# A change to a kernel

A Trainium2 kernel in raw Bass. Each change is traced through the code before it is run; then its result is given, and at the end why.

## The inputs

From the reference program:

~~~python
D_MODEL = 1024
BATCH = 1
SEQ = 512
DEPTH = 1
D_HEAD = 64
NSA_HEADS = 8
NSA_KV_HEADS = 2
NSA_GROUP = NSA_HEADS // NSA_KV_HEADS
D_NSA = NSA_HEADS * D_HEAD
D_KV = NSA_KV_HEADS * D_HEAD
N_BRANCH = 3
N_GATES = NSA_HEADS * N_BRANCH
CMP_BLOCK = 32
CMP_STRIDE = 16
CMP_HIDDEN = 256
SEL_BLOCK = 64
SEL_TOPK = 16
WINDOW = 512
Q_BLOCK = 64
GMLP_GROUPS = 8
GMLP_GROUP_DIM = 64
D_GMLP = GMLP_GROUPS * GMLP_GROUP_DIM
CHUNK = 128
D_MIX = D_NSA + D_GMLP
D_PROJ = D_NSA + 6 * D_KV + N_GATES + 2 * D_GMLP
SPLITS = (D_NSA, D_NSA + D_KV, D_NSA + 2 * D_KV, D_NSA + 3 * D_KV, D_NSA + 4 * D_KV, D_NSA + 5 * D_KV, D_NSA + 6 * D_KV, D_NSA + 6 * D_KV + N_GATES)
REL_BUCKETS = 32
REL_MAX_DIST = 128
D_FF = 2816
CONV_WIDTH = 3
EPS = 1e-6
NEG_INF = -1e30
FORCED_SCORE = 1e4
_first_inputs = first_inputs
_narrow_inputs = first_inputs
DEPTH_2 = 2
CHUNK_2 = 64
Q_BLOCK_2 = 128
ROPE_THETA = 10000.0
RMS_EPS = 1e-6
A_HEADS = D_MODEL // 128
A_HEAD_DIM = 64
IDX_HEADS = 8
def setup_inputs(seed=0):
    out = dict(first_inputs(seed))
    for name, value in second_inputs(seed + 1).items():
        if name != "x":
            out[name + "_2"] = value
    for name, value in third_inputs(seed + 2).items():
        if name != "x":
            out[name + "_3"] = value
    return out
def setup_inputs(seed=0):
    import zlib
    import numpy as np
    out = dict(_drawn_inputs(seed))
    spreads = {}
    factors = {'cmp_b1_k': 3.767, 'k_norm_cmp': 2.838}
    for name, (base, spread) in spreads.items():
        noise = np.random.default_rng([zlib.crc32(name.encode()), seed]).standard_normal(out[name].shape)
        drawn = base * np.exp(spread * noise) if base else spread * noise
        out[name] = jnp.asarray(drawn.astype(out[name].dtype))
    for name, factor in factors.items():
        out[name] = (out[name] * factor).astype(out[name].dtype)
    return out
~~~

## The kernel

This version passes the check below. Parts that the changes do not touch are left out, as marked.

~~~python
import math
from contextlib import ExitStack, contextmanager
import numpy as np
import concourse.bass as bass
from concourse import mybir
from concourse.alu_op_type import AluOpType as ALU
F32 = mybir.dt.float32
ACT = mybir.ActivationFunctionType
AX_X = mybir.AxisListType.X
P = 128
T = 512
TT = T // P
# ... lines 13 to 26 left out
RING_AT = H_AT + 2 * KD * T
# ... lines 28 to 30 left out
WORK_AT = CONST_AT + CONST_WORDS
# ... lines 32 to 45 left out
        self.psum = nc.alloc_psum_tensor("psum", [P, BANKS, BANK], F32)
# ... lines 47 to 95 left out
    def __init__(self, engine, sem, base=0):
        self.engine, self.sem, self.base, self.n = engine, sem, base, 0
# ... lines 98 to 107 left out
    engine.nop(nofuse=True)
def pairs(n):
    return n // 2, n % 2
def norm_stage(core, ones, gain, out=None, following=None):
# ... lines 112 to 118 left out
    with stage(nc, *UNIT_SEMS, "squared_act", "squared_dve", "summed", "warm", "mean_ready", "root_ready",
               "inverted", "normed", "rounded", "rests", starts=UNIT_STARTS) as (block, *sems):
        squared_act, squared_dve, summed, warm, mean_ready, root_ready, inverted, normed, rounded, rests = sems[8:]
        def rest(engine, k):
            engine.wait_ge(rounded, k + 1)
            engine.tensor_tensor(core.h_lo[:, k, :], whole[:, k, :], core.h_hi[:, k, :].bitcast(F32),
                                 ALU.subtract).then_inc(rests, 1)
# ... lines 126 to 129 left out
        def _(act):
# ... lines 131 to 136 left out
            for k in range(KD if out is None else 0):
                act.wait_ge(normed, k + 1)
                nc.scalar.activation(core.h_hi[:, k, :], whole[:, k, :], ACT.Copy).then_inc(rounded, 1)
# ... lines 140 to 172 left out
def round_unit(core, act, sems, c, half, per, a=1, n=UNIT):
# ... lines 174 to 176 left out
    hi = core.w_hi[:, half, :].rearrange("p (a b) -> p a b", a=a)[:, :, 0:n]
    core.nc.scalar.activation(hi, core.raw(half, a)[:, :, 0:n], ACT.Copy).then_inc(rounded[half], 1)
def rest_unit(core, dve, sems, c, half, a=1, n=UNIT):
    rounded, split = sems[2:4], sems[4:6]
    dve.wait_ge(rounded[half], c + 1)
    hi, lo = (w[:, half, :].rearrange("p (a b) -> p a b", a=a)[:, :, 0:n] for w in (core.w_hi, core.w_lo))
    core.nc.vector.tensor_tensor(lo, core.raw(half, a)[:, :, 0:n], hi.bitcast(F32), ALU.subtract
                                 ).then_inc(split[half], 1)
def load_following(core, sp, sems, following, done):
    for half, (a, src) in enumerate(following or ()):
        load_unit(core, sp, sems, done[half], half, a, src)
    for half in range(2 if following else 0):
# ... lines 189 to 191 left out
        a, src = following[0]
# ... lines 193 to 195 left out
        a, src = following[0]
# ... lines 197 to 205 left out
        starts.update(loaded0=16, loaded1=16)
    if prepared == SPLIT:
        starts.update(rounded0=1, split0=2)
# ... lines 209 to 216 left out
def walk(engine, n, visit, ahead=None, first=None):
# ... lines 218 to 233 left out
    nc.tensor.matmul(bank, l_hi, r_hi, start=start, stop=False)
    nc.tensor.matmul(bank, l_hi, r_lo, start=False, stop=False)
    return nc.tensor.matmul(bank, l_lo, r_hi, start=False, stop=stop)
def seen(core, half, a, k, lo, hi):
    b = UNIT // a
    return [w[:, half, k * b + lo:k * b + hi] for w in (core.w_hi, core.w_lo)]
def project(core, weight, cols, dst, func, conv=None, to_tokens=False, prepared=0, following=None):
# ... lines 241 to 331 left out
def rows_product(core, src, tiles, weight, finish, prepared=0, following=None, loads=(), add=None):
    nc = core.nc
    units = tiles // 2
# ... lines 335 to 338 left out
    with stage(nc, *UNIT_SEMS, "source_rounded", "banks_full", "finished", "extra_in", "added",
# ... lines 340 to 378 left out
        def _(act):
            def split(c, j):
                for half in halves(c):
                    hold(act, used[half], c + 1)
                    nc.scalar.activation(core.s_hi[:, half, :, :], src[:, bass.ds(4 * c + 2 * half, 2), :],
                                         ACT.Copy).then_inc(source_rounded, 1)
# ... lines 385 to 390 left out
        def _(dve):
            def split(c, j):
                for half in halves(c):
                    dve.wait_ge(source_rounded, 2 * c + half + 1)
                    source_rest = nc.vector.tensor_tensor(
                        core.s_lo[:, half, :, :], src[:, bass.ds(4 * c + 2 * half, 2), :],
                        core.s_hi[:, half, :, :].bitcast(F32), ALU.subtract)
# ... lines 398 to 412 left out
DH = 64
LAYERS_2 = 2
A_HEADS, IDX_HEADS, IDX_DIM, B_HEADS = 8, 8, 32, 4
# ... lines 416 to 429 left out
CT = CHUNK_COLS // P
class Ring:
    SEMS = ("loaded0", "loaded1", "rounded0", "rounded1", "split0", "split1", "used0", "used1")
    STARTS = {"split0": 1, "split1": 1, "used0": 1, "used1": 1}
    def __init__(self, core, sems, ready=0, turn=0):
        self.core = core
        self.loaded, self.rounded, self.split, self.used = sems[0:2], sems[2:4], sems[4:6], sems[6:8]
        self.units, self.uses, self.turn, self.ready = [0, 0], [0, 0], turn, ready
    def take(self, counts, uses):
        return Units(self, counts, uses)
class Units:
    def __init__(self, ring, counts, uses):
        self.ring, self.core = ring, ring.core
# ... lines 443 to 446 left out
        for half, s in enumerate(self.slots):
# ... lines 448 to 454 left out
    def round(self, act, c, half, per, a=1, n=UNIT):
# ... lines 456 to 458 left out
        hi = self.core.w_hi[:, s, :].rearrange("p (a b) -> p a b", a=a)[:, :, 0:n]
        self.core.nc.scalar.activation(hi, self.core.raw(s, a)[:, :, 0:n], ACT.Copy).then_inc(r.rounded[s], 1)
    def rest(self, dve, c, half, a=1, n=UNIT):
        s, r = self.slots[half], self.ring
        dve.wait_ge(r.rounded[s], self.at[half] + c + 1)
        hi, lo = (w[:, s, :].rearrange("p (a b) -> p a b", a=a)[:, :, 0:n] for w in (self.core.w_hi, self.core.w_lo))
        self.core.nc.vector.tensor_tensor(lo, self.core.raw(s, a)[:, :, 0:n], hi.bitcast(F32), ALU.subtract
# ... lines 466 to 473 left out
    def seen(self, half, a, k, lo, hi):
        return seen(self.core, self.slots[half], a, k, lo, hi)
    def used(self, ins, half):
        ins.then_inc(self.ring.used[self.slots[half]], 1)
class Rows:
    SEMS = ("source_rounded",)
    FIRST = (4, 5, 6, 7, 0, 1, 2, 3)
    def __init__(self, ring, src, tiles, weight, sems, source_ready=None, banks_free=None):
        self.core, self.src, self.weight = ring.core, src, weight
# ... lines 483 to 486 left out
        self.units = ring.take(counts, [counts[h] + (KD - 1 if h == last else 0) for h in range(2)])
# ... lines 488 to 506 left out
        core, units = self.core, self.units
# ... lines 508 to 521 left out
    def split_source(self, act, c, half):
# ... lines 523 to 527 left out
        self.core.nc.scalar.activation(self.core.s_hi[:, s, :, :], self.src[:, bass.ds(4 * c + 2 * half, 2), :], ACT.Copy
                                       ).then_inc(self.source_rounded, 1)
    def source_rest(self, dve, c, half):
        s = self.units.slots[half]
        dve.wait_ge(self.source_rounded, 2 * c + half + 1)
        return self.core.nc.vector.tensor_tensor(
            self.core.s_lo[:, s, :, :], self.src[:, bass.ds(4 * c + 2 * half, 2), :],
            self.core.s_hi[:, s, :, :].bitcast(F32), ALU.subtract)
# ... lines 536 to 562 left out
        c, half = self.last
        self.units.wait_used(engine, half, c + m + 1)
class Norm:
    SEMS = ("residual", "gained", "rested", "squared", "summed", "sum_ready", "mean_ready", "root_ready", "inverted")
    def __init__(self, core, ones, rows, gain, by_token, sems):
        self.core, self.ones, self.rows, self.gain, self.by_token = core, ones, rows, gain, by_token is not None
# ... lines 569 to 577 left out
    def gain_up(self, act, k):
        act.wait_ge(self.residual, k + 1)
        self.core.nc.scalar.activation(self.core.h_hi[:, k, :], self.core.x[:, k, :], ACT.Copy,
                                       scale=self.gain[:, k:k + 1]).then_inc(self.gained, 1)
    def rest(self, dve, k):
        dve.wait_ge(self.gained, k + 1)
        self.core.nc.vector.scalar_tensor_tensor(
            out=self.core.h_lo[:, k, :], in0=self.core.x[:, k, :], scalar=self.gain[:, k:k + 1],
            in1=self.core.h_hi[:, k, :].bitcast(F32), op0=ALU.mult, op1=ALU.subtract).then_inc(self.rested, 1)
# ... lines 587 to 637 left out
class Gated:
    SEMS = ("scaled", "silus", "made", "biased", "convolved", "conv_steps")
    STARTS = {"made": CT + 1}
    def __init__(self, ring, norm, gate_w, up_w, hidden, conv, sems):
        self.core, self.norm, self.weights, self.hidden = ring.core, norm, (gate_w, up_w), hidden
        self.taps, self.width, self.bias = conv if conv else (None, 0, None)
        self.conv = conv
        self.units = ring.take((FF_CHUNKS,) * 2, (CT * FF_CHUNKS,) * 2)
# ... lines 646 to 655 left out
        core = self.core
# ... lines 657 to 659 left out
        norm, units = self.norm, self.units
# ... lines 661 to 708 left out
        nc, scratch, width, units = self.core.nc, self.scratch, self.width, self.units
# ... lines 710 to 746 left out
        units, norm = self.units, self.norm
# ... lines 748 to 761 left out
        units, norm = self.units, self.norm
# ... lines 763 to 787 left out
class Tokens:
    SEMS = ("stored",)
    def __init__(self, ring, norm, weight, dst, sems):
        self.core, self.norm, self.weight, self.dst = ring.core, norm, weight, dst
        n = len(CHUNKS_2)
        self.units = ring.take((n, n), (n, 4 * n))
# ... lines 794 to 802 left out
        core, n = self.core, CHUNKS_2[c][1]
# ... lines 804 to 807 left out
        norm, units = self.norm, self.units
# ... lines 809 to 845 left out
    def store(self, act, c, m):
# ... lines 847 to 850 left out
        to, bank = self.dst[:, m, at:at + n], self.bank(c, m)
# ... lines 852 to 855 left out
        self.core.nc.scalar.activation(to, bank, ACT.Copy, scale=self.norm.stat[:, m:m + 1]).then_inc(self.stored, 1)
# ... lines 857 to 882 left out
class Select:
    SEMS = ("flipped", "rounded", "rested", "doubled", "dotted", "relued", "weighed", "scaled", "masked", "picked", "dve_steps", "pool_steps")
    STARTS = {"picked": 3}
# ... lines 886 to 890 left out
    def __init__(self, core, picker, pr, stored, rope, chunk_mask, ident, sems):
        self.core, self.picker, self.pr, self.stored, self.rope = core, picker, pr, stored, rope
        self.chunk_mask, self.ident = chunk_mask, ident
        (self.flipped, self.rounded, self.rested, self.doubled, self.dotted, self.relued, self.weighed, self.scaled, self.masked, self.picked,
# ... lines 895 to 904 left out
    def parts(self, n):
        hi, twice, lo = (self.qT[IDX_DIM * r:IDX_DIM * (r + 1), n, :] for r in range(3))
        return (hi, twice, lo) if n < IDX_HEADS else (hi, lo, twice)
# ... lines 908 to 910 left out
        core, nc = self.core, self.core.nc
# ... lines 912 to 931 left out
    def on_scalar(self, act, s, m):
        core, nc = self.core, self.core.nc
        for n in self.flips_at(s, m):
            act.wait_ge(self.flipped, n + 1)
            nc.scalar.activation(self.parts(n)[0], core.bank(6 + n % 2)[0:IDX_DIM, :], ACT.Copy).then_inc(self.rounded, 1)
        for n in self.jobs_at(s, m):
            nk = P * (self.JOBS[n][0] + 1)
            act.wait_ge(self.dotted, n + 1)
            if n >= 4:
                act.wait_ge(self.weighed, n - 3)
            nc.scalar.activation(self.relu[:, n % 4, 0:nk], core.bank(6 + n % 2)[:, 0:nk], ACT.Relu
                                 ).then_inc(self.relued, 1)
    def on_vector(self, dve, s):
# ... lines 945 to 957 left out
        for m in range(4):
            for n in self.flips_at(s, m):
                hi, twice, lo = self.parts(n)
                dve.wait_ge(self.rounded, n + 1)
                nc.vector.tensor_tensor(lo, self.core.bank(6 + n % 2)[0:IDX_DIM, :], hi.bitcast(F32), ALU.subtract
# ... lines 963 to 968 left out
    def weigh(self, dve, n):
# ... lines 970 to 974 left out
        if h == 0:
            nc.vector.tensor_scalar(acc, relu, weight, None, ALU.mult).then_inc(self.weighed, 1)
        else:
            dve.wait_ge(self.weighed, n)
            nc.vector.scalar_tensor_tensor(out=acc, in0=relu, scalar=weight, in1=acc,
                                           op0=ALU.mult, op1=ALU.add).then_inc(self.weighed, 1)
        if h == IDX_HEADS - 1:
            dve.wait_ge(self.weighed, n + 1)
            last = acc[:, nk - P:nk]
            nc.vector.tensor_tensor(last, last, self.chunk_mask, ALU.add).then_inc(self.masked, 1)
    def on_pool(self, pool):
        for n in range(IDX_HEADS + 1):
            hi, twice, lo = self.parts(n)
            pool.wait_ge(self.rounded, n + 1)
            self.core.nc.gpsimd.tensor_copy(twice, hi).then_inc(self.doubled, 1)
# ... lines 990 to 994 left out
def dense_chain(core, ones, src, out_w, gain, gate, up, down, conv=None, after=None, prepared=LOADED):
    nc = core.nc
    hidden = core.work(0, KF, T)
    parts = [("ring", Ring.SEMS, Ring.STARTS), ("out", Rows.SEMS, {}), ("norm", Norm.SEMS, {}),
             ("gated", Gated.SEMS, Gated.STARTS), ("down", Rows.SEMS, {})]
    if after:
        parts += [("norm2", Norm.SEMS, {}), ("proj", Tokens.SEMS, {}), ("select", Select.SEMS, Select.STARTS)]
    names = [f"{part}_{n}" for part, sems, _ in parts for n in sems]
    starts = {f"{part}_{n}": v for part, _, own in parts for n, v in own.items()}
    starts.update(ring_loaded0=16, ring_loaded1=16, ring_rounded0=int(prepared == SPLIT))
    with stage(nc, *names, "added", starts=starts) as (block, *all_sems):
        named = dict(zip(names, all_sems))
        added = all_sems[-1]
        own = lambda part, sems: [named[f"{part}_{n}"] for n in sems]
        ring = Ring(core, own("ring", Ring.SEMS), ready=prepared)
        rows_out = Rows(ring, src, KD, out_w, own("out", Rows.SEMS))
        norm = Norm(core, ones, rows_out, gain, None, own("norm", Norm.SEMS))
        gated = Gated(ring, norm, gate, up, hidden, conv, own("gated", Gated.SEMS))
        rows_down = Rows(ring, hidden, KF, down, own("down", Rows.SEMS), gated.hidden_ready, gated.banks_free)
        if after:
            gain2, weight, dst, stats, picker, rope, chunk_mask, ident = after
            norm2 = Norm(core, ones, rows_down, gain2, stats, own("norm2", Norm.SEMS))
            proj = Tokens(ring, norm2, weight, dst, own("proj", Tokens.SEMS))
            select = Select(core, picker, dst, proj.stored, rope, chunk_mask, ident, own("select", Select.SEMS))
# ... lines 1019 to 1060 left out
def flip(core, jobs, ident, following=None, loaded=False, writes=()):
    nc = core.nc
    with stage(nc, "turned", "stored_act", "stored_dve", "written", *UNIT_SEMS,
# ... lines 1064 to 1095 left out
        def _(act):
            if loaded:
                round_following(core, act, sems, following, 0, 1)
            store(act, 0, lambda to, what, scale: nc.scalar.activation(to, what, ACT.Copy, scale=scale))
# ... lines 1100 to 1106 left out
def flip_split(core, jobs, ident, doubled=()):
    nc = core.nc
    with stage(nc, "turned", "rounded", "rested", "copied") as (block, turned, rounded, rested, copied):
        @block.sync
        def _(sp):
            for n, hi, lo in doubled:
                sp.wait_ge(rounded, n)
                sp.dma_start(hi[DH:P].bitcast(F32), hi[0:DH].bitcast(F32)).then_inc(copied, 16)
                sp.wait_ge(rested, n)
                sp.dma_start(lo[DH:P].bitcast(F32), lo[0:DH].bitcast(F32)).then_inc(copied, 16)
            if doubled:
                sp.wait_ge(copied, 32 * len(doubled))
        def bank_of(n, hi):
            c, w = hi.shape
            return core.bank(n % BANKS)[0:c, 0:w]
        @block.tensor
        def _(pe):
            for n, (sources, hi, lo, scale) in enumerate(jobs):
                if n >= BANKS:
                    pe.wait_ge(rested, n - BANKS + 1)
                at, c = 0, hi.shape[0]
# ... lines 1128 to 1133 left out
        def _(act):
            for n, (sources, hi, lo, scale) in enumerate(jobs):
                act.wait_ge(turned, n + 1)
                nc.scalar.activation(hi, bank_of(n, hi), ACT.Copy, scale=1.0 if scale is None else scale
                                     ).then_inc(rounded, 1)
        @block.vector
        def _(dve):
            for n, (sources, hi, lo, scale) in enumerate(jobs):
                dve.wait_ge(rounded, n + 1)
                if scale is None:
                    nc.vector.tensor_tensor(lo, bank_of(n, hi), hi.bitcast(F32), ALU.subtract).then_inc(rested, 1)
                else:
                    nc.vector.scalar_tensor_tensor(out=lo, in0=bank_of(n, hi), scalar=scale, in1=hi.bitcast(F32),
                                                   op0=ALU.mult, op1=ALU.subtract).then_inc(rested, 1)
def attend(core, scratch_at, ident, units, q_of, k_of, v_of, v_jobs, bias_of, out_of, width, scale,
# ... lines 1149 to 1162 left out
    with stage(nc, "v_cleared", "v_ready", "scored", "biased", "exp_done", "turned", "stored_act", "stored_dve",
               "weighed", "inverted", "gated", "out_done", "added", "other_steps",
               starts={"other_steps": started}) as (
            block, v_cleared, v_ready, scored, biased, exp_done, turned, stored_act, stored_dve,
            weighed, inverted, gated, out_done, added, other_steps):
# ... lines 1168 to 1173 left out
        def store(engine, n, put):
            engine.wait_ge(turned, n + 1)
            if n >= DEPTH:
                engine.wait_ge(weighed, n - DEPTH + 1)
# ... lines 1178 to 1180 left out
        def _(pool):
# ... lines 1182 to 1185 left out
            if add_of:
                for g in range(groups):
                    pool.wait_ge(out_done, g + 1)
# ... lines 1189 to 1191 left out
        def _(pe):
            for n in range(steps + 3):
                if n < steps:
# ... lines 1195 to 1197 left out
                    k_hi, k_lo = k_of(u, nk)
                    q = q_of(u)[:, t * P:(t + 1) * P]
                    nc.tensor.matmul(core.bank(n % DEPTH)[:, 0:nk], q, k_hi, start=True, stop=False)
                    nc.tensor.matmul(core.bank(n % DEPTH)[:, 0:nk], q, k_lo, start=False, stop=True).then_inc(scored, 1)
# ... lines 1202 to 1209 left out
                if n >= 3:
# ... lines 1211 to 1216 left out
                    if g >= 2:
                        pe.wait_ge(out_done, g - 1)
# ... lines 1219 to 1222 left out
                    mm.then_inc(weighed, 1)
        @block.vector
        def _(dve):
            def finish(g):
                bank = core.bank(6 + g % 2).rearrange("p (t w) -> p t w", t=per_bank)
                f = factors[:, g % 2, 0:per_bank].unsqueeze(2)
                dve.wait_ge(weighed, per_bank * (g + 1))
# ... lines 1230 to 1236 left out
                nc.vector.tensor_tensor(out_of(g), bank[:, :, 0:width], f.broadcast_to([P, per_bank, width]), ALU.mult
                                        ).then_inc(out_done, 1)
# ... lines 1239 to 1265 left out
def attend_layer(core, scratch_at, ident, pr, q_at, k_at, q_split, k_hi, k_lo, v_of, bias_of, out_of, width, scale, dve_from,
                 beside):
# ... lines 1268 to 1271 left out
    units = A_HEADS
# ... lines 1273 to 1287 left out
    def split_after(n):
        j = early + n // 2
        return j if n % 2 and j < splits else None
    def parts(j):
        u = j // 2
        bank = split_bank(j)
        if j % 2:
# ... lines 1295 to 1303 stand in the diff
            by = [sum(by_dve(m) == who for m in range(n + 1)) for who in (False, True)]
            if by_dve(n):
                engine.wait_ge(stored_dve, by[1])
            else:
                engine.wait_ge(stored_act, by[0])
        def store(engine, n, put):
            engine.wait_ge(turned, n + 1)
            if n >= DEPTH:
                engine.wait_ge(weighed, n - DEPTH + 1)
            kw = keys(n)
# ... lines 1314 to 1328 stand in the diff
            beside.on_pool(pool)
        @block.tensor
        def _(pe):
            def split(j):
                u = j // 2
                if j >= 3:
                    pe.wait_ge(rested, last_on_bank(j) + 1)
                for t in range(TT):
                    at = (k_at, q_at)[j % 2] + DH * u
                    mm = nc.tensor.transpose(split_bank(j)[0:DH, t * P:(t + 1) * P], pr[:, t, at:at + DH], ident)
                mm.then_inc(split_turned, 1)
            for j in range(early):
                split(j)
            for n in range(steps + 3):
                if n < steps:
# ... lines 1344 to 1350 stand in the diff
                    nc.tensor.matmul(core.bank(n % DEPTH)[:, 0:nk], q, k_hi[:, u, 0:nk], start=True, stop=False)
                    nc.tensor.matmul(core.bank(n % DEPTH)[:, 0:nk], q, k_lo[:, u, 0:nk], start=False, stop=True
                                     ).then_inc(scored, 1)
                if 2 <= n < steps + 2:
                    s = n - 2
                    pe.wait_ge(exp_done, s + 1)
                    if s >= 2:
# ... lines 1358 to 1361 left out
                if n >= 3:
# ... lines 1363 to 1366 left out
                    if s == 0:
                        beside.wait_ones(pe)
                        pe.wait_ge(rested, early)
                    if g >= 2:
                        pe.wait_ge(out_done, g - 1)
                    for c in range(t + 1):
                        mm = nc.tensor.matmul(core.bank(6 + g % 2)[:, at:at + columns],
                                              pt[:, s % DEPTH, c * P:(c + 1) * P], v_of(u, c, columns),
                                              start=(c == 0), stop=(c == t))
                    mm.then_inc(weighed, 1)
                if split_after(n):
                    split(split_after(n))
        @block.vector
        def _(dve):
            def rest(j):
# ... lines 1382 to 1386 stand in the diff
                f = factors[:, g % 2, 0:per_bank].unsqueeze(2)
                dve.wait_ge(weighed, per_bank * (g + 1))
                nc.vector.reciprocal(f, bank[:, :, width:width + 1]).then_inc(inverted, 1)
                dve.wait_ge(inverted, g + 1)
                nc.vector.tensor_tensor(out_of(g), bank[:, :, 0:width], f.broadcast_to([P, per_bank, width]), ALU.mult
                                        ).then_inc(out_done, 1)
            for j in range(early):
                rest(j)
            for n in range(steps + 4):
                if n < steps:
                    u, t, nk = n // TT, n % TT, keys(n)
                    dve.wait_ge(scored, n + 1)
                    if n == 0:
                        beside.wait_bias(dve)
# ... lines 1401 to 1405 left out
                    beside.on_vector(dve, n)
                if n and split_after(n - 1):
                    rest(split_after(n - 1))
                if 2 <= n < steps + 2 and by_dve(n - 2):
                    store(dve, n - 2, nc.vector.tensor_copy).then_inc(stored_dve, 1)
                if n >= 4 and (n - 4) % per_bank == per_bank - 1:
                    finish((n - 4) // per_bank)
        @block.scalar
        def _(act):
            def rounding(j):
# ... lines 1416 to 1420 stand in the diff
            for n in range(steps + 2):
                if n >= 2 and not by_dve(n - 2):
                    store(act, n - 2, nc.scalar.copy).then_inc(stored_act, 1)
                if n < steps:
                    nk = keys(n)
                    act.wait_ge(biased, n + 1)
                    if n >= DEPTH:
                        act.wait_ge(turned, n - DEPTH + 1)
                    nc.scalar.activation(pb[:, n % DEPTH, 0:nk], sb[:, n % DEPTH, 0:nk], ACT.Exp, scale=-1.0,
                                         bias=stats[:, n % 4, :]).then_inc(exp_done, 1)
                    beside.on_scalar(act, n)
# ... lines 1432 to 1449 left out
def load_columns(core, rows_at, groups, ident, loads=(), jobs=()):
# ... lines 1451 to 1461 left out
        for src in entries:
# ... lines 1463 to 1470 left out
Q_HEADS, KV = 8, 2
# ... lines 1472 to 1488 left out
def head_norms(core, views, at, loads=(), following=None):
# ... lines 1490 to 1507 left out
    with stage(nc, "squared_act", "squared", "summed", "mean_ready", "root_ready", "inverted", "scaled", "loaded") as (
# ... lines 1509 to 1531 left out
        def _(dve):
            own = pieces[1::2] if by_act else pieces
            for x, s, m, width in own:
# ... lines 1535 to 1712 left out
def compressed_attention(core, at, turned_at, ident, q_of, k_hi, k_lo, blocked, bias, gates, row_valid, mixed):
# ... lines 1714 to 1720 left out
    with stage(nc, "cleared", "valid_ready", "scored", "biased", "top_ready", "shifted", "exp_done", "summed", "inverted",
               "gated", "weighted", "turned", "turned_act", "turned_dve", "weighed", "stored_act", "stored_dve") as (
            block, cleared, valid_ready, scored, biased, top_ready, shifted, exp_done, summed, inverted,
            gated, weighted, turned, turned_act, turned_dve, weighed, stored_act, stored_dve):
# ... lines 1725 to 1728 left out
        def _(pe):
            for t in range(TT):
                for h in range(Q_HEADS):
                    cell = core.bank(t)[:, h * CMP_ROWS:(h + 1) * CMP_ROWS]
                    q = q_of(h)[:, t * P:(t + 1) * P]
                    nc.tensor.matmul(cell, q, k_hi[:, h // GROUP, :], start=True, stop=False)
                    mm = nc.tensor.matmul(cell, q, k_lo[:, h // GROUP, :], start=False, stop=True)
# ... lines 1736 to 1744 left out
            for t in range(TT):
# ... lines 1746 to 1751 left out
                mm.then_inc(weighed, 1)
        @block.vector
        def _(dve):
# ... lines 1755 to 1769 left out
            nc.vector.tensor_tensor(rows, rows, by_rows(top), ALU.subtract).then_inc(shifted, 1)
# ... lines 1771 to 1782 left out
            for t in (1, 3):
                dve.wait_ge(weighed, t + 1)
                nc.vector.tensor_copy(mixed[:, t, 0:D_Q], core.bank(t)[:, 0:D_Q]).then_inc(stored_dve, 1)
        @block.scalar
        def _(act):
# ... lines 1788 to 1791 left out
            for t in (0, 2):
                act.wait_ge(weighed, t + 1)
                nc.scalar.copy(mixed[:, t, 0:D_Q], core.bank(t)[:, 0:D_Q]).then_inc(stored_act, 1)
def first_block(core, a, scratch_dram, ident, ones, gains, loads, jobs, start):
# ... lines 1796 to 1806 left out
    k_hi = core.over("first_k_hi", WORK_AT + at + 8 * T, 2 * KV, T)
    scratch_at = at + 12 * T
    k_lo = core.over("first_k_lo", WORK_AT + scratch_at, 2 * KV, T)
# ... lines 1810 to 1830 left out
    project(core, w_in, D_PROJ, pr, None, to_tokens=True, prepared=SPLIT)
# ... lines 1832 to 1873 left out
    for b, lo in enumerate((KS_COL, KW_COL)):
        jobs += [([pr[:, t, lo + g * DH:lo + (g + 1) * DH] for t in range(TT)], k_hi[0:DH, b * KV + g, :],
                  k_lo[0:DH, b * KV + g, :], heads_cols[0:DH, 2 + b:3 + b]) for g in range(KV)]
    jobs += [([pr[:, t, Q_COL + h * DH:Q_COL + (h + 1) * DH] for t in range(TT)], q_split[0:DH, h, :],
              q_split[DH:P, h, :], None) for h in range(Q_HEADS)]
    flip_split(core, jobs, ident, [(KV, kc_hi[:, :, 0:CMP_N], kc_lo[:, :, 0:CMP_N]),
                                   (2 * KV, k_hi[:, 0:KV, :], k_lo[:, 0:KV, :]),
                                   (3 * KV, k_hi[:, KV:2 * KV, :], k_lo[:, KV:2 * KV, :])])
# ... lines 1882 to 1888 left out
    attend(core, WORK_AT + attend_at, ident, len(unit),
           q_of=lambda u: q_split[:, unit[u][2], :],
           k_of=lambda u, n: (k_hi[:, unit[u][1] * KV + unit[u][0], 0:n], k_lo[:, unit[u][1] * KV + unit[u][0], 0:n]),
# ... lines 1892 to 1907 left out
    half = d // 2
# ... lines 1909 to 1927 left out
class Picker:
    TILES = range(1, TT)
    def __init__(self, core, scratch_at):
        self.core = core
# ... lines 1932 to 1937 left out
    STARTED = len(TILES) * (EARLY + 1)
# ... lines 1939 to 1953 left out
class Choose:
    SEMS = ("ones_ready", "masked", "loaded", "late", "chosen")
    STARTS = {"late": Picker.STARTED}
    def __init__(self, core, picker, picks, chunk_mask, loads, ones):
        self.core, self.picker, self.picks, self.chunk_mask, self.loads = core, picker, picks, chunk_mask, loads
# ... lines 1959 to 1963 left out
    def on_sync(self, sp):
        for dst, src in self.loads:
            sp.dma_start(dst, src).then_inc(self.loaded, 16)
# ... lines 1967 to 1989 left out
class Difference:
    SEMS = ("lam_steps", "mean_ready", "root_ready", "exponents", "exps", "lam_ready", "differed", "squared", "summed",
            "reciprocal_ready", "normed", "gain_ready", "cleared", "loaded")
    STARTS = {}
# ... lines 1994 to 1996 left out
        self.core, self.ob, self.mixed, self.lam, self.words = core, ob, mixed, lam, words
# ... lines 1998 to 2010 left out
    def on_sync(self, sp):
        if self.zeros:
            sp.wait_ge(self.cleared, len(self.zeros))
        for dst, src in self.loads:
            sp.dma_start(dst, src).then_inc(self.loaded, 16)
# ... lines 2016 to 2033 left out
    def on_vector(self, dve, n):
# ... lines 2035 to 2040 left out
        if n == 2:
            dve.wait_ge(self.exps, 1)
            v.tensor_tensor(words[:, 4:5], words[:, 3:4], words[:, 2:3], ALU.subtract).then_inc(self.lam_steps, 1)
            dve.wait_ge(self.lam_steps, 1)
            v.tensor_tensor(words[:, 5:6], words[:, 4:5], words[:, 6:7], ALU.subtract).then_inc(self.lam_ready, 1)
# ... lines 2046 to 2072 left out
def second_block(core, a, tables, gains, chunk_mask, ident, ones, third):
# ... lines 2074 to 2078 left out
    q_split, k_hi, k_lo = (core.over(n, RING_AT + 8 * T * m, A_HEADS, T)
# ... lines 2080 to 2083 left out
    core.const_used = WORK_AT - 4 * DH - 10
# ... lines 2085 to 2088 left out
    for layer in range(LAYERS_2):
# ... lines 2090 to 2095 left out
        attend_layer(core, scratch_at, ident, pr, QB_AT, KB_AT, q_split, k_hi, k_lo,
# ... lines 2097 to 2099 left out
                     width=2 * DH, scale=DH ** -0.5, dve_from=A_HEADS * TT, beside=choose)
# ... lines 2101 to 2103 left out
        attend_layer(core, scratch_at, ident, pr, QA_AT, KA_AT, q_split, k_hi, k_lo,
# ... lines 2105 to 2107 left out
                     width=DH, scale=DH ** -0.5, dve_from=A_HEADS * TT // 2, beside=difference)
# ... lines 2109 to 2160 left out
    SEMS = ("stored", "based", "convolved", "conv_steps", "spilled0", "spilled1")
    CONVOLVED, BY_TOKEN, BY_FEATURE = range(3)
    def __init__(self, ring, plan, conv, banks, staging, sems):
        self.core, self.plan, self.banks, self.staging = ring.core, plan, banks, staging
# ... lines 2165 to 2168 left out
        self.units = ring.take((n, n), (n, 4 * n))
# ... lines 2170 to 2189 left out
        core, f = self.core, half * KD // 2 + k
# ... lines 2191 to 2198 left out
        c, half = divmod(s, 2)
# ... lines 2200 to 2269 left out
class States:
    SEMS = ("small_cleared", "small_in", "residual_saved", "small_rounded", "small_split", "made", "emptied_act", "emptied_dve", "decay_steps", "ready",
            "exp_done", "coefficient", "beta_done", "sums_ready", "rows_saved", "tokens_ready", "ends_ready", "factors",
            "clipped", "decayed", "timed", "weighted", "ends", "state_steps", "pool_steps", "added", "gated", "squared", "mean_ready", "root_ready",
            "inverted", "scaled_act", "scaled_dve",
            "rows_in0", "rows_in1", "rows_in2", "rows_in3", "rows_in4", "rows_in5")
# ... lines 2276 to 2291 left out
        self.core, self.columns, self.ident, self.keep, self.d_skip = core, columns, ident, keep, d_skip
# ... lines 2293 to 2334 left out
        engine.wait_ge(self.emptied_dve, sum(self.by_dve(k, w) for _, k, w in self.JOBS[0:n + 1]))
# ... lines 2336 to 2346 left out
        for dst, src in self.small_loads:
            sp.dma_start(dst, src).then_inc(self.small_in, 16)
    def on_sync(self, sp, s):
        if s == 4:
            sp.wait_ge(self.residual_final, KD)
            sp.dma_start(self.x_dram, self.core.x).then_inc(self.residual_saved, 16)
        if s == 7:
            sp.wait_ge(self.sums_ready, TT)
            sp.wait_ge(self.beta_done, 1)
            sp.dma_start(self.rows_dram, self.sums[0:S_HEADS, :]).then_inc(self.rows_saved, 16)
            sp.dma_start(self.delta_dram[:, 0, :], self.sums[G_ROW:G_ROW + G_HEADS, :]).then_inc(self.rows_saved, 16)
            sp.dma_start(self.delta_dram[:, 1, :], self.beta).then_inc(self.rows_saved, 16)
            sp.wait_ge(self.rows_saved, 48)
            sp.wait_ge(self.residual_saved, 16)
        for h in self.HEADS.get(s - 1, ()):
            if h >= self.RING:
                self.wait_made(sp, "head", h - self.RING)
            sp.dma_start(self.decay[:, h % self.RING, :], self.rows_dram[h].partition_broadcast(P)
                         ).then_inc(self.rows_in[h % self.RING], 16)
# ... lines 2366 to 2369 left out
        core, nc = self.core, self.core.nc
        n, bank = self.index[kind, which], self.bank(kind, which)
# ... lines 2372 to 2443 left out
    def keep_y(self, act, k):
        self.wait_made(act, "turn_y", k)
        self.core.nc.scalar.activation(self.y_T[:, k, :], self.bank("turn_y", k), ACT.Copy, scale=self.norm_cols[:, k:k + 1]
                                       ).then_inc(self.emptied_act, 1)
    def scale_y(self, act, t, g):
        y = self.xs[:, t, g * 4 * P:(g + 1) * 4 * P]
        n = g * TT + t
        self.core.nc.scalar.activation(y, y, ACT.Copy, scale=self.ms[:, 2, n:n + 1]).then_inc(self.scaled_act, 1)
# ... lines 2452 to 2456 left out
    def on_scalar(self, act, s):
        nc = self.core.nc
        if s == 0:
            act.wait_ge(self.small_in, 16 * len(self.small_loads))
            nc.scalar.activation(self.small_hi, self.small_w.rearrange("p k n -> p (k n)"), ACT.Copy
# ... lines 2462 to 2509 left out
    def start(self, dve, s):
        nc = self.core.nc
        if s == 0:
            self.steps = Count(dve, self.decay_steps)
            dve.wait_ge(self.small_rounded, 1)
            nc.vector.tensor_tensor(self.small_lo, self.small_w.rearrange("p k n -> p (k n)"), self.small_hi.bitcast(F32),
                                    ALU.subtract).then_inc(self.small_split, 1)
# ... lines 2517 to 2520 left out
        if s == 6:
# ... lines 2522 to 2526 left out
            nc.vector.tensor_tensor(self.to_end, self.last[:, :, 0:S_HEADS], self.sums_tok[:, :, 0:S_HEADS], ALU.subtract
# ... lines 2528 to 2534 left out
        bank = self.bank("small", 0)
# ... lines 2536 to 2617 left out
        bank, to = self.bank("state", (g, j)), self.state[:, j, :]
# ... lines 2619 to 2702 left out
class TwoNorms:
    SEMS = ("paired", "residual", "squared", "total", "mean_ready", "root_ready", "steps", "inverted", "diag_act", "diag_dve",
            "spread", "whole", "rounded", "rested", "final")
    def __init__(self, core, ident, ones, rows, first, second, words, sems):
        self.core, self.ident, self.ones, self.rows, self.first, self.second = core, ident, ones, rows, first, second
# ... lines 2708 to 2758 left out
    def roots(self, act):
# ... lines 2760 to 2764 left out
        for t in range(TT):
            nc.scalar.activation(self.diag[:, 0, t, :], self.ident, ACT.Copy, scale=s[:, 5, t:t + 1]).then_inc(self.diag_act, 1)
# ... lines 2767 to 2779 left out
    def round(self, act, k):
        act.wait_ge(self.whole, k + 1)
        self.core.nc.scalar.activation(self.core.h_hi[:, k, :], self.full[:, k, :], ACT.Copy).then_inc(self.rounded, 1)
    def rest(self, dve, k):
        dve.wait_ge(self.rounded, k + 1)
        self.core.nc.vector.tensor_tensor(self.core.h_lo[:, k, :], self.full[:, k, :], self.core.h_hi[:, k, :].bitcast(F32),
                                          ALU.subtract).then_inc(self.rested, 1)
# ... lines 2787 to 2794 left out
def chain_into_states(core, ident, ones, src, out_w, gain, gate, up, down, first, second, words, plan, conv, following, states):
    nc = core.nc
    hidden = core.work(0, KF, T)
    parts = [("ring", Ring.SEMS, Ring.STARTS), ("out", Rows.SEMS, {}), ("norm", Norm.SEMS, {}),
             ("gated", Gated.SEMS, Gated.STARTS), ("down", Rows.SEMS, {}), ("norms", TwoNorms.SEMS, {}),
# ... lines 2800 to 2803 left out
    with stage(nc, *names, starts=starts) as (block, *all_sems):
        named = dict(zip(names, all_sems))
        own = lambda part, sems: [named[f"{part}_{n}"] for n in sems]
# ... lines 2807 to 2813 left out
        rider = States(core, columns, ident, residual_final=norms.final, sems=own("states", States.SEMS), **states)
# ... lines 2815 to 2898 left out
class Deltas:
# ... lines 2900 to 2936 left out
    def on_sync(self, sp, s):
        if s == 2:
            sp.dma_start(self.merged_dram, self.merged).then_inc(self.merged_saved, 16)
        if s == self.INVERT + 3:
            sp.wait_ge(self.factors_ready, 1)
            sp.dma_start(self.factors_dram, self.factors).then_inc(self.factors_saved, 16)
            sp.wait_ge(self.factors_saved, 16)
            sp.wait_ge(self.merged_saved, 16)
            half = G_HEADS // 2
            for first, to, sem in ((G_HEADS, self.k_spread, self.k_factors), (0, self.q_spread, self.q_factors)):
                for n in (0, half):
                    sp.dma_start(to[:, n:n + half, :], self.factors_dram[first + n:first + n + half].partition_broadcast(P)
                                 ).then_inc(sem, 16)
        for h in self.heads(s - self.ROWS_AHEAD):
            if h >= 3:
                sp.wait_ge(self.queries_scaled, h - 2)
                sp.wait_ge(self.products, 2 * (h - 2))
            sp.dma_start(self.spread[:, h % 3], self.rows_dram[h].partition_broadcast(P)).then_inc(self.rows_in[h % 3], 16)
# ... lines 2955 to 3072 left out
def delta_front(core, plan, conv, staging, **deltas):
# ... lines 3074 to 3078 left out
    with stage(nc, *names, starts=starts) as (block, *all_sems):
        named = dict(zip(names, all_sems))
        own = lambda part, sems: [named[f"{part}_{n}"] for n in sems]
        ring = Ring(core, own("ring", Ring.SEMS), ready=SPLIT)
        columns = Columns(ring, plan, conv, TILE_BANKS, staging, own("columns", Columns.SEMS))
        rider = Deltas(core, columns, sems=own("deltas", Deltas.SEMS), **deltas)
# ... lines 3085 to 3170 left out
def delta_solve(core, ident, level_masks, couple_T, inverse_T, loads, **inputs):
# ... lines 3172 to 3183 left out
    with stage(nc, "joined", "part_ready", "part_stored", "updates", "updated", "first_turned", "turned", "turned_stored",
# ... lines 3185 to 3187 left out
        side = Inputs(core, inverse_T=inverse_T, sems=own, **inputs)
# ... lines 3189 to 3263 left out
        def _(dve):
            eye = ident.unsqueeze(1).broadcast_to([P, TT, P])
            side.factors(dve)
            for i in bodies:
                if i:
                    dve.wait_ge(finished, WIDE * i)
                for u in range(WIDE):
                    dve.wait_ge(part_ready, in_all(i, 0, u))
                    nc.vector.tensor_tensor(tiled(inv[:, u, :]), eye, tiled(core.bank(u)), ALU.subtract).then_inc(updated, 1)
# ... lines 3273 to 3604 left out
~~~

## The check

Each version is built for the chip and then run in the instruction-level simulator with its race detector on. The run must end, and the outputs must be finite and agree with the reference within bounds. A version can fail by a data race, a semaphore race, a deadlock, NaN or inf, wrong values, a read of memory that it has not written, or a refusal by the build. The simulator fills memory that was never written with NaN and refuses most reads of bytes that still belong to an earlier tile. The race detector takes semaphore waits and drains, with what follows from them, as order. Queue order serves between TensorE's matmuls and transposes, except in the row-tile case below; on another engine it does not order a compute instruction's write after an earlier compute instruction's read, whatever the distance. It also counts as data races, when nothing orders them, two engines on one PSUM bank and 32-partition quadrant, reads included; two matmuls from different row tiles of one tiling mode into one bank and quadrant; and two Pool instructions in which different Q7 cores both read or both write the same 16 partitions, the cores being counted from each operand's start partition. A wait on an engine's compute instruction covers its earlier compute instructions. Most reads of SBUF or PSUM bytes last written under another tensor's name are refused, padding included.

## Change 1, to the kernel above

~~~diff
--- before.py
+++ after.py
@@ -1295,9 +1295,9 @@
             return bank[0:DH], q_split[0:DH, u, :], q_split[DH:P, u, :]
         return bank[0:DH], k_hi[0:DH, u, :], k_lo[0:DH, u, :]
     with stage(nc, "split_turned", "rounded", "rested", "scored", "biased", "exp_done", "turned", "stored_act", "stored_dve",
-               "weighed", "inverted", "out_done", "copied0", "copied1", *beside.SEMS, starts=beside.STARTS) as (
+               "weighed", "inverted", "out_done", "doubled_act", "doubled_dve", "copied0", "copied1", *beside.SEMS, starts=beside.STARTS) as (
             block, split_turned, rounded, rested, scored, biased, exp_done, turned, stored_act, stored_dve,
-            weighed, inverted, out_done, *own):
+            weighed, inverted, out_done, doubled_act, doubled_dve, *own):
         copied, own = own[0:2], own[2:]
         beside.take(own)
         def stored(engine, n):
@@ -1314,15 +1314,16 @@
             return put(pt[:, n % DEPTH, 0:kw], core.bank(3 + n % 2)[:, 0:kw])
         @block.sync
         def _(sp):
-            beside.on_sync(sp)
-            for u in range(units):
-                if u >= 2:
-                    sp.wait_ge(copied[u % 2], 32 * (u // 2))
+            for u in range(1, units):
+                if u >= 3:
+                    sp.wait_ge(copied[u % 2], 32 * ((u - 1) // 2))
                 for ready, k in ((rounded, k_hi), (rested, k_lo)):
                     sp.wait_ge(ready, 2 * u + 1)
                     sp.dma_start(k[DH:P, u, :].bitcast(F32), k[0:DH, u, :].bitcast(F32)).then_inc(copied[u % 2], 16)
+                if u == 1:
+                    beside.on_sync(sp)
             for half in range(2):
-                sp.wait_ge(copied[half], 32 * (units // 2))
+                sp.wait_ge(copied[half], 32 * ((units - 1 + half) // 2))
             beside.end_sync(sp)
         @block.gpsimd
         def _(pool):
@@ -1344,7 +1345,11 @@
                     u, t, nk = n // TT, n % TT, keys(n)
                     if t == 0:
                         pe.wait_ge(rested, 2 * u + 2)
-                        pe.wait_ge(copied[u % 2], 32 * (u // 2 + 1))
+                        if u:
+                            pe.wait_ge(copied[u % 2], 32 * ((u + 1) // 2))
+                        else:
+                            pe.wait_ge(doubled_act, 1)
+                            pe.wait_ge(doubled_dve, 1)
                     if n >= DEPTH:
                         pe.wait_ge(biased, n - DEPTH + 1)
                     q = q_split[:, u, t * P:(t + 1) * P]
@@ -1382,6 +1387,8 @@
                 src, hi, lo = parts(j)
                 dve.wait_ge(rounded, j + 1)
                 nc.vector.tensor_tensor(lo, src, hi.bitcast(F32), ALU.subtract).then_inc(rested, 1)
+                if j == 0:
+                    nc.vector.tensor_tensor(k_lo[DH:P, 0, :], src, hi.bitcast(F32), ALU.subtract).then_inc(doubled_dve, 1)
             def finish(g):
                 bank = core.bank(6 + g % 2).rearrange("p (t w) -> p t w", t=per_bank)
                 f = factors[:, g % 2, 0:per_bank].unsqueeze(2)
@@ -1416,6 +1423,8 @@
                 src, hi, lo = parts(j)
                 act.wait_ge(split_turned, j + 1)
                 nc.scalar.activation(hi, src, ACT.Copy).then_inc(rounded, 1)
+                if j == 0:
+                    nc.scalar.activation(k_hi[DH:P, 0, :], src, ACT.Copy).then_inc(doubled_act, 1)
             for j in range(early):
                 rounding(j)
             for n in range(steps + 2):
~~~

### Trace

1. The diff, hunk by hunk.
   - Hunk 1: two semaphores, `doubled_act` and `doubled_dve`, enter the stage and its unpacking, ahead of `copied0`.
   - Hunk 2: the sync loop runs `range(1, units)`, so head 0 is no longer copied by DMA. The reuse wait and final waits are renumbered, and `beside.on_sync(sp)` moves behind head 1's copies.
   - Hunk 3: TensorE's wait at `t == 0` uses `copied` for `u >= 1` and the two new semaphores for `u == 0`.
   - Hunk 4: `rest(0)` on VectorE gains a second `tensor_tensor` from the split bank and `k_hi[0:DH, 0]` into `k_lo[DH:P, 0, :]`.
   - Hunk 5: `rounding(0)` on ScalarE gains a second `activation` from the split bank into `k_hi[DH:P, 0, :]`.

2. Hunk 1: do the names line up? The stage list has `out_done`, `doubled_act`, `doubled_dve`, `copied0`, `copied1`, then the rider's. The unpacking takes the first two new ones by name, and `*own` begins at `copied0`. `copied, own = own[0:2], own[2:]` therefore still splits correctly. Neither new name has a start value, so both presumably begin at 0, and each is raised once by 1. The waits are for 1. This closes.

3. Hunk 2, the `copied` counts, with `units = A_HEADS = 8`. Each head raises its semaphore by 2 * 16 = 32.
   - u=1 raises `copied[1]` to 32 and u=2 raises `copied[0]` to 32, neither after a wait.
   - u=3 waits `copied[1] >= 32 * (2 // 2) = 32`, which head 1 supplies.
   - u=4 waits `copied[0] >= 32 * (3 // 2) = 32`, from head 2.
   - u=7 waits `copied[1] >= 32 * 3 = 96`, from heads 1, 3, 5.
   - At the end, half 0 waits 32 * (7 // 2) = 96 (heads 2, 4, 6) and half 1 waits 32 * (8 // 2) = 128 (heads 1, 3, 5, 7).
   Each wait asks for everything issued so far on its semaphore, so a later DMA's partial increments cannot fill it. No semaphore race arises here.

4. Hunk 3, the same counts on TensorE. u=1: 32 * (2 // 2) = 32. u=2: 32 * (3 // 2) = 32. u=6: 32 * 3 = 96. u=7: 32 * 4 = 128. But does a TensorE wait for head u-2 lie between uses? The sync engine holds each semaphore to one head in flight, and 32 is the total through head 1, so a wait for 32 means that head 1 has landed. These are right.

5. Could the moved `beside.on_sync(sp)` deadlock? It now follows waits for `rounded >= 3` and `rested >= 3`, the results of job 2. For `Difference` it waits for `cleared` and issues loads; for `Choose` the printed part issues loads. Job 2 needs `split(2)`, and the printed `split` waits for `rested` only for j >= 3. Whether job 2 falls among `early` is in left-out lines. If it does, no rider wait precedes it on TensorE, ScalarE or VectorE. If it does not, `beside.wait_bias(dve)` at n == 0 might need the loads; the printed lines do not settle that, so nothing is concluded.

6. Hunks 4 and 5, legality. `src` is `bank[0:DH]`, PSUM partitions 0-63, read by ScalarE and VectorE, both of which may read PSUM. The outputs start at partition 64 of SBUF. The passing code already sends `bank[0:DH]` to `q_split[DH:P, u, :]` on VectorE. The new VectorE op has one PSUM input and one SBUF input, within the one-PSUM-tensor limit. The written rows 64-127 of head 0 are exactly those the DMA used to fill, with the same rounding of the same source, so the values agree.

7. Who reads `hi` and the rows written? `hi` is `k_hi[0:DH, 0]`, written by ScalarE before `rounded` = 1, and VectorE waited for that. ScalarE's second write goes to `k_hi[DH:P, 0]`, disjoint partitions. TensorE's first read of head 0's K waits for `rested >= 2`, `doubled_act >= 1` and `doubled_dve >= 1`. SBUF access for head 0 is ordered.

8. The PSUM side: what orders ScalarE's second read of `split_bank(0)` against VectorE's reads of the same bank? ScalarE's sequence for j = 0 is:
   - wait `split_turned >= 1`;
   - `activation(hi, src)`, raising `rounded` to 1;
   - `activation(k_hi[DH:P, 0, :], src)`, raising `doubled_act` to 1.
   VectorE's sequence is:
   - `dve.wait_ge(rounded, j + 1)`, which is `rounded >= 1`;
   - `tensor_tensor(lo, src, ...)`, reading `src`;
   - `tensor_tensor(k_lo[DH:P, 0, :], src, ...)`, reading `src`.
   `rounded` = 1 comes from ScalarE's first activation. A wait covers that instruction and earlier ones, not the activation that follows. `doubled_act` is waited on only by TensorE at n = 0, and VectorE never waits for it. In the other direction, ScalarE waits for neither `rested` nor `doubled_dve` before its second read; its only wait is `split_turned`.

9. Do these accesses collide by the rules? Both use the same bank and partitions 0-63, quadrants 0 and 1. All are reads, but the Trainium skill's PSUM page says that two different engines on one bank and quadrant at once raise `PSUM_COLLISION`, ScalarE reading with VectorE reading included, with wrong data for the readers. The check counts this as a data race too. In time the overlap is natural: `rounded` releases VectorE just as ScalarE starts its second 512-column read. In the former code, one ScalarE read was followed through `rounded` by one VectorE read, so the pair was ordered.

10. Is the bank also rewritten too early? `split(j)` for j >= 3 waits `rested >= last_on_bank(j) + 1`. If job 0 is the last on that bank, the value is 1, raised by VectorE's first operation and covering neither the second VectorE read nor ScalarE's second read. The bank map is in left-out lines, so this is a possible second race of the same kind, and step 8 does not need it.

11. Weighing. The counts, names, operands and values of the change hold on the printed lines. The unordered pair in step 8 exists on every schedule, since no semaphore path joins ScalarE's second read of the split bank to VectorE's reads of it, and it occurs at the very start of `attend_layer`. The forecast is that the race detector reports a PSUM bank conflict between ScalarE and VectorE on the bank of job 0, before any output can be compared.

Verdict before the run: it fails with a data race (chance of passing: 4 in 100).

### Result

The version failed with a data race.

~~~text
PsumBankConflict: PSUM bank conflict (core 0): DVE READ(psum) and the earlier Activation READ(psum) both use PSUM bank 5, partitions 0-31, and nothing orders them: the earlier instruction is Activation instruction #420 and engine DVE is only synchronized with Activation instructions through #419.
Prior Instruction I-7998 : ACT Activation out=[dt.float32r@second_k_hi_7193_set+262144:[[4096, 64], [1, 512]]] in=[dt.float32@psum_set+2560:[[4096, 64], [1, 512]], 0, 1, 0] func=ActivationFunctionType.Copy  update:S[doubled_act_I-7195]++1
Current Instruction I-7732 : DVE TensorTensor wait:S[rounded_I-7195]>=1 out=[dt.float32r@second_k_lo_7194_set:[[4096, 64], [1, 512]]] in=[dt.float32@psum_set+2560:[[4096, 64], [1, 512]], dt.float32@second_k_hi_7193_set:[[4096, 64], [1, 512]]] op=AluOpType.subtract  update:S[rested_I-7195]++1
~~~

## Trying a fix

Step 8 names it: Activation #420 is the `doubled_act` copy, and `rounded` orders DVE only through #419, on bank 5. Raising `rounded` after both ScalarE reads supplies the order. Step 10's uncovered VectorE read is mended alike: `rested` goes on the later operation.

~~~diff
--- before.py
+++ after.py
@@ -1387,7 +1387,7 @@
                 src, hi, lo = parts(j)
                 dve.wait_ge(rounded, j + 1)
-                nc.vector.tensor_tensor(lo, src, hi.bitcast(F32), ALU.subtract).then_inc(rested, 1)
                 if j == 0:
                     nc.vector.tensor_tensor(k_lo[DH:P, 0, :], src, hi.bitcast(F32), ALU.subtract).then_inc(doubled_dve, 1)
+                nc.vector.tensor_tensor(lo, src, hi.bitcast(F32), ALU.subtract).then_inc(rested, 1)
             def finish(g):
                 bank = core.bank(6 + g % 2).rearrange("p (t w) -> p t w", t=per_bank)
@@ -1423,7 +1423,7 @@
                 src, hi, lo = parts(j)
                 act.wait_ge(split_turned, j + 1)
-                nc.scalar.activation(hi, src, ACT.Copy).then_inc(rounded, 1)
                 if j == 0:
                     nc.scalar.activation(k_hi[DH:P, 0, :], src, ACT.Copy).then_inc(doubled_act, 1)
+                nc.scalar.activation(hi, src, ACT.Copy).then_inc(rounded, 1)
             for j in range(early):
                 rounding(j)
~~~

VectorE's wait for `rounded >= 1` now covers both ScalarE reads, and a TensorE wait for `rested >= 1` covers both VectorE reads and, through them, ScalarE's. `hi` is still written before VectorE reads it. No count changes. The remaining risk is the moved `beside.on_sync(sp)`: head 1 needs job 3 rested before step 4 is scored, which forces `early >= 3`, so job 2 is early and a deadlock there is unlikely. A pass is likely. Chance of passing: 91 in 100.

The patched version passed the check.

The run confirms that the two swaps together pass the check, and with them the moved `beside.on_sync(sp)`; nothing ran on a chip. The patch cures the fault and keeps all of the change. VectorE now starts on job 0 after both ScalarE reads; the shared bank requires some order between the two engines' reads, and this is one that serves. The VectorE hunk was not run alone, and whether it was needed rests on the left-out bank map.

## Why change 1 failed

The deciding rule is in the check and in the Trainium skill's PUSM page, "PSUM — Partial Sum Buffer": two engines on one bank and quadrant conflict when nothing orders them, reads included. A wait on an engine's compute instruction covers that instruction and its earlier compute instructions, not later ones. Before the change there was a single ScalarE read, and `rounded` covered it.

A chip would be at risk too (not run): the page reports `PSUM_COLLISION` and wrong data for ScalarE and VectorE reads that overlap.

The trace in hindsight. The forecast was right, and step 8 decided it: the wait for `rounded` "covers that instruction and earlier ones, not the activation that follows". Step 9's read-against-read rule is the one applied.

Step 5 says of a later job 2 that "the printed lines do not settle that". They do, given that the kernel above passes: TensorE at n = 4 waits for `rested >= 4`, while VectorE has by then rested only the early jobs and the one split after n = 1, so `early` is at least 3 and job 2 is early. The patched version ran without a deadlock.

Step 10 rested on the left-out bank map. Its possible early rewrite was not reported, and the patched version rules it out, since `rested` now covers both VectorE reads and, through `rounded`, both ScalarE reads.

To carry over. When an access to a PSUM bank and quadrant is added after the instruction whose increment releases another engine onto them, check that something orders the two engines: the increment moved to the last access, or another wait. A wait on an engine's compute instruction covers that instruction and its earlier compute instructions, not later ones, and two engines' reads of one PSUM bank and quadrant conflict too when nothing orders them.
